# A change to a kernel

A Trainium2 kernel in raw Bass. Each change is traced through the code before it is run; then its result is given, and at the end why.

## The inputs

From the reference program:

~~~python
D_MODEL = 1024
BATCH = 1
SEQ = 512
DEPTH = 2
DEC_BATCH = 8
DEC_SEQ = 1
PAST_LEN = 4096
PAGE_SIZE = 128
MLA_HEADS = 8
Q_RANK = 384
KV_RANK = 256
NOPE_DIM = 64
ROPE_DIM = 32
V_DIM = 64
MLA_WIDTH = MLA_HEADS * V_DIM
ROPE_THETA = 10000.0
Q_BLOCK = 128
GMLP_GROUPS = 8
GMLP_CHUNK = 128
GMLP_WIDTH = 512
GMLP_GDIM = GMLP_WIDTH // GMLP_GROUPS
GLA_HEADS = 4
GLA_DK = 64
GLA_DV = 128
GLA_KW = GLA_HEADS * GLA_DK
GLA_VW = GLA_HEADS * GLA_DV
GLA_GATE_RANK = 16
GLA_TAU = 16.0
GLA_CHUNK = 64
N_BRANCH = 3
D_FF = ((8 * D_MODEL // 3 + 255) // 256) * 256
IN_SPLITS = (Q_RANK, KV_RANK, ROPE_DIM, GMLP_WIDTH, GMLP_WIDTH, GLA_KW, GLA_KW, GLA_VW,
             GLA_GATE_RANK, GLA_VW, N_BRANCH * D_MODEL)
D_IN = sum(IN_SPLITS)
kernel_name = 'hybrid_mla_gmlp_gla_decoder_step'
~~~

The reference program's inputs, by name, type and shape:

~~~text
x_prompt: float32 [1, 512, 1024]
x_sample: float32 [8, 1, 1024]
cache_ckv: float32 [2, 320, 128, 256]
cache_krope: float32 [2, 320, 128, 32]
state_gla: float32 [2, 8, 4, 64, 128]
page_table: int32 [8, 32]
g_mix: float32 [2, 1024]
w_in: float32 [2, 1024, 6320]
g_q: float32 [2, 384]
w_uq: float32 [2, 384, 8, 96]
g_kv: float32 [2, 256]
w_uk: float32 [2, 256, 8, 64]
w_uv: float32 [2, 256, 8, 64]
g_v: float32 [2, 512]
b_v: float32 [2, 512]
w_s: float32 [2, 8, 128, 128]
b_s: float32 [2, 8, 128]
w_a2: float32 [2, 16, 256]
b_a: float32 [2, 256]
g_gla: float32 [2, 128]
w_pa: float32 [2, 512, 1024]
w_pb: float32 [2, 512, 1024]
w_pc: float32 [2, 512, 1024]
w_o: float32 [2, 1024, 1024]
g_ffn: float32 [2, 1024]
w_gu: float32 [2, 1024, 5632]
w_down: float32 [2, 2816, 1024]
g_final: float32 [1024]
~~~

## The kernel

This version passes the check below. Parts that the changes do not touch are left out, as marked.

~~~python
import numpy as np
from contextlib import ExitStack
import concourse.bass as bass
from concourse import mybir
F32, F32R, BF16, I32 = mybir.dt.float32, mybir.dt.float32r, mybir.dt.bfloat16, mybir.dt.int32
ALU, ACT, AX = mybir.AluOpType, mybir.ActivationFunctionType, mybir.AxisListType
D, TP, TS, DEPTH, DEC = 1024, 512, 8, 2, 8
T, HT = TP + TS, (TP + TS) // 2
KD = D // 128
PAGE, NPG = 128, 32
H, QR, KVR, NOPE, ROPE = 8, 384, 256, 64, 32
GW, GH, GV = 512, 4, 128
DFF = 2816
KF = DFF // 128
C_Q, C_KV, C_KR, C_U, C_V = 0, 384, 640, 672, 1184
# ... lines 16 to 71 left out
def host_slab(name, v, l):
    def rows(w, k0, nk, cols):
# ... lines 74 to 76 left out
    if name in ("krA", "krB"):
        d = np.arange(32) if name == "krA" else (np.arange(32) + 16) % 32
        return rows(v["w_in"], 0, 8, C_KR + np.tile(d, 4))
    if name == "uv":
        return rows(v["w_uv"], 0, 2, block(0, 512))
    if name[:2] == "uk":
        return rows(v["w_uk"], 0, 2, block(128 * int(name[2])))
    if name[0] == "q":
# ... lines 85 to 87 left out
        return rows(v["w_uq"], 0, 3, 96 * h + np.concatenate(parts))
    if name[0] == "P":
        return rows(v[("w_pa", "w_pb", "w_pc")[int(name[1])]], 0, 4, block(128 * int(name[2])))
    if name[:2] == "wo":
        return rows(v["w_o"], 0, 8, block(128 * int(name[2])))
    if name[:2] in ("gt", "up"):
        return rows(v["w_gu"], 0, 8, block((DFF if name[:2] == "up" else 0) + 128 * int(name[2:])))
    if name[:2] == "dn":
        i = int(name[3])
        return rows(v["w_down"], 8 * i, min(8, KF - 8 * i), block(128 * int(name[2])))
    if name == "ga":
        c = C_GA
    elif name[:2] == "gv":
        c = C_GV + (2 * int(name[2]) + int(name[3])) * 128
    elif name[:2] == "gg":
        c = C_GG + (2 * int(name[2]) + int(name[3])) * 128
    elif name[:3] == "ckv":
        c = C_KV + int(name[3]) * 128
    elif name[:2] in ("cq", "gq", "gk"):
        c = {"cq": C_Q, "gq": C_GQ, "gk": C_GK}[name[:2]] + int(name[2]) * 128
    elif name[0] == "g":
# ... lines 109 to 111 left out
    return rows(v["w_in"], 0, 8, block(c))
# ... lines 113 to 175 left out
def plan():
    groups, slabs, narrow = [], [], set()
    def lin(*names):
        for n in names:
            groups.append(n)
            slabs.append((n, n))
    lin("ckv0")
    groups.append("n1")
    lin("ckv1", "krA")
    groups.append("nkv")
    lin("krB", "cq0", "cq1", "cq2")
    groups.extend(["nq", "v01", "v23", "smpT"])
    slabs.append(("uv", "v23"))
    def key(j):
        groups.append(f"k{j}")
        slabs.append((f"uk{j}", f"k{j}"))
    def scores(h):
        groups.extend([f"s{h}a", f"s{h}b"])
    lin("v0", "q0", "q1")
    key(0)
    lin("v1")
    scores(0)
    lin("q2", "v2")
    for h in range(8):
        if h < 7:
            scores(h + 1)
        if h:
            groups.append(f"o{h - 1}")
        groups.append(f"pt{h}a")
        if h in PROMPT_FILLERS:
            lin(PROMPT_FILLERS[h])
        else:
            groups.extend({4: ["bm"], 5: ["ql"], 7: ["bv", "Sn"]}[h])
        if h % 2 == 0 and h < 6:
            key((h + 2) // 2)
        groups.append(f"pt{h}b")
        if h + 3 < 8:
            lin(f"q{h + 3}")
    groups.extend(["K0", "o7"])
    wide = len(groups)
    for n, name in enumerate(KEY_FILLERS):
        lin(name)
        groups.extend(f"K{w // 4}" for w in range(KEY_START[n], KEY_START[n + 1]) if w % 4 == 0)
        if n == 2:
            groups.extend(["vt01", "vt23"])
        if n == 4:
            groups.extend([f"mx{i}" for i in range(4)])
    groups.extend(["at", "as"])
    lin("g10")
    groups.extend(["pn", "pt0n", "O"])
    for c in range(8):
        if c < 7:
            groups.append(f"pt{c + 1}n")
        if c == 2:
            groups.append("bb")
        lin(f"P1{c}")
# ... lines 232 to 238 stand in the diff
            (lin if name[0] in "gP" else groups.append)(name)
    groups.extend(["Kt0", "Kt1"])
    lin("P03")
    groups.extend(["U0", "U1"])
    lin("g05")
    groups.append("oc0")
    lin("P04")
    groups.extend(["no00", "no01", "oc1"])
    lin("g06")
    groups.extend(["no10", "no11"])
    lin("P05", "g07", "P06", "P07", "g20", "g21")
    for m in range(8):
        lin(f"P2{m}")
        if m < 6:
            lin(f"g2{m + 2}")
    lin(*[f"wo{m}" for m in range(8)])
    for f in range(KF):
        lin(f"gt{f}")
        if f == 0:
            groups.append("n2")
        lin(f"up{f}")
    for m in range(8):
        groups.append(f"dn{m}")
        slabs.extend((f"dn{m}{i}", f"dn{m}") for i in range(3))
    return groups, slabs, narrow
def prompt_banks(g):
    fixed = {"n1": [6, 7], "nq": [4, 5], "v01": [6, 7], "v23": [0, 1], "smpT": [5], "q0": [6, 7], "q1": [0, 1], "bm": [3, 4], "bv": [3, 4], "ql": [3, 4], "Sn": [0]}
    if g in fixed:
        return fixed[g]
    if len(g) == 2 and g[1].isdigit():
        return {"v": [3, 4], "u": [3, 4], "q": [6, 7], "k": [2], "o": [5]}.get(g[0])
    if len(g) == 3 and g[0] == "s" and g[1].isdigit():
        return {"a": [0, 1], "b": [2]}[g[2]]
    if g[:2] == "pt" and g[3] in "ab":
        return {"a": [6, 7], "b": [5]}[g[3]]
    return None
def places(groups, narrow):
    at, before, held, turn = {}, {}, {}, 0
    first, used = {}, [-3, -3, -2, -2, -4, -4, -1, -1]
    for n, g in enumerate(groups):
        if prompt_banks(g):
            banks = prompt_banks(g)
        elif g[0] == "K" and g[1].isdigit():
            banks = [6 + int(g[1:]) % 2]
        elif g == "O":
            banks = [7]
        elif g[:2] == "pt" and g[3:] == "n":
            banks = [6]
        elif g == "D0":
            banks = [6, 7]
        elif g in ("mx1", "mx3"):
            banks = [at[f"mx{int(g[2]) - 1}"] + 1]
        elif g[:2] in ("wo", "dn"):
            banks = [2 * (int(g[2]) % 3), 2 * (int(g[2]) % 3) + 1]
        elif g in narrow:
# ... lines 294 to 303 left out
        before[g] = sorted({held[b] for b in banks if b in held}, key=groups.index)
# ... lines 305 to 321 left out
def trunk(nc, a, known):
    groups, slabs, narrow = plan()
    first_bank, before, ahead = places(groups, narrow)
    si = {n: i for i, (n, _) in enumerate(slabs)}
    NS = len(slabs)
    stack = ExitStack()
    with stack:
# ... lines 329 to 361 left out
        brh, brl = {}, {}
        cursor[0] = x_at
        brh[1], brl[1] = sb("hbh", [128, 4, T], F32R), sb("hbl", [128, 4, T], F32R)
        cursor[0] = x_at
        brh[0], brl[0] = sb("hah", [128, 4, T], F32R), sb("hal", [128, 4, T], F32R)
# ... lines 367 to 420 left out
        wuvf = sb("wuvf", [128, 2, 512])
        Oacc, OT = sb("Oacc", [128, KVR]), sb("OT", [128, 2, 128])
# ... lines 423 to 436 left out
        pT.append(sb("pT1", [128, 4, 128]))
# ... lines 438 to 452 left out
        brh[2], brl[2] = sb("hch", [128, 4, T], F32R), sb("hcl", [128, 4, T], F32R)
# ... lines 454 to 485 left out
        Salls.append(sb("Sall1", [128, 5, 128]))
# ... lines 487 to 495 left out
        def bank(g, b=0):
            return PS[:, first_bank[g] + b, :]
# ... lines 498 to 502 left out
        def rows(w, l, k0, nk, c0, m):
# ... lines 504 to 527 left out
        def _(dve):
# ... lines 529 to 531 left out
            def weights(i):
                while split[0] <= min(max(S.layer, 0) * NS + i + AHEAD, DEPTH * NS - 1):
                    k = split[0]
                    n = slab_columns(slabs[k % NS][0])
                    s = k % RAW_RING
                    dve.wait_ge(*upto(f"whi {k}"))
                    dve.tensor_tensor(wl[s][:, 0:n], raw[s][:, 0:n], wh[k % W_RING][:, 0:n].bitcast(F32), ALU.subtract).then_inc(*mark("w_low_ready", f"wlo {k}"))
                    split[0] += 1
            def lo(name, pieces):
                dve.wait_ge(*upto(f"hi {name}"))
                for n, (dst, src, high) in enumerate(pieces):
                    ins = dve.tensor_tensor(dst, src, high.bitcast(F32), ALU.subtract)
                    if n == len(pieces) - 1:
                        ins.then_inc(*mark("low_ready", f"lo {name}"))
# ... lines 546 to 561 left out
            def normed(n, src, gain, dh, dl, prefix, place=None):
                pend = []
                for k in range(n):
# ... lines 565 to 570 left out
                    pend.append((k, y))
# ... lines 572 to 607 left out
            for l in range(DEPTH):
# ... lines 609 to 721 left out
                for h in range(8):
# ... lines 723 to 734 left out
                    elif h == 5:
                        latent_queries()
                    elif h == 7:
# ... lines 738 to 755 left out
                def spatial():
                    dve.wait_ge(*upto("u scaled"))
                    pend = []
                    for i in range(4):
# ... lines 760 to 769 left out
                        pend.append((i, y))
                        if len(pend) == 2 or i == 3:
                            for ii, yy in (pend if i == 3 else [pend.pop(0)]):
                                dve.wait_ge(*upto(f"y hb{ii}"))
                                lo(f"hb{ii}", [(brl[1][:, ii, :], yy[:, :], brh[1][:, ii, :])])
                for n, name in enumerate(KEY_FILLERS):
# ... lines 776 to 783 left out
                    elif name[:2] == "gq":
                        dve.wait_ge(*upto("ha kept"))
# ... lines 786 to 810 left out
                def gate(j, m):
                    dve.wait_ge(*upto(f"pe g{j}{m}"))
                    dve.wait_ge(*own())
                    if (j, m) == (1, 0):
                        dve.wait_ge(*upto("lo hb3"))
                    dve.tensor_tensor(halves(gsig[m % 2][:, :]), pair(f"g{j}{m}"), halves(rs[:, :]), ALU.mult).then_inc(*mark("gate_scaled", f"gate {j}{m}"))
# ... lines 817 to 868 left out
                            dve.wait_ge(*upto(f"read V{8 * c - 1}"))
                        evac(f"pt{c + 1}n", pT[(c + 1) % 2][:, :, :].rearrange("p a b -> p (a b)"), bank(f"pt{c + 1}n"))
                    if c == 1:
                        dve.wait_ge(*upto("softplus"))
                        dve.tensor_tensor(ztok[:, :, :], ztok[:, :, :], stok[:, :, :], ALU.subtract)
                        dve.tensor_tensor(zsm[:, 0, :], zsm[:, 0, :], zsm[:, 1, :], ALU.subtract).then_inc(*mark("value_ready", "lf"))
                    weights(si[f"P1{c}"])
                    if c == 5:
                        for p in range(2):
                            dve.wait_ge(*upto(f"free gq{p}"))
                            dve.wait_ge(*upto(f"free gk{p}"))
                        dve.wait_ge(*upto("free bb"))
                        dve.wait_ge(*upto("pe pt2n"))
                        for i in range(3):
                            difference(i)
                    if c == 6:
                        dve.wait_ge(*upto("pe pt6n"))
                        for i in range(2):
                            decayed(i)
                            difference(i + 3)
                    if c == 7:
                        for i in (2, 3):
                            decayed(i)
                            difference(i + 3)
                    merged(1, c)
                    weights(si[f"g1{c + 1}" if c < 7 else "g00"])
                gate(0, 0)
                dve.wait_ge(*upto("exps 7"))
                dve.tensor_reduce(rec[:, 0:1], lc[:, :], AX.X, ALU.add).then_inc(*mark("dve_step"))
                dve.wait_ge(*own())
                dve.reciprocal(rec[:, 1:2], rec[:, 0:1]).then_inc(*mark("dve_step"))
                dve.wait_ge(*own())
                dve.tensor_scalar(rec[:, 2:4], newm[:, 8:10], rec[:, 1:2], None, ALU.mult).then_inc(*mark("dve_step"))
                dve.wait_ge(*own())
                dve.wait_ge(*upto("pe O"))
                dve.tensor_scalar(Oacc[:, :], bank("O")[:, 0:256], rec[:, 2:3], None, ALU.mult).then_inc(*mark("dve_step"))
                dve.wait_ge(*own())
                dve.scalar_tensor_tensor(Oacc[:, :], bank("O")[:, 256:512], rec[:, 3:4], Oacc[:, :], ALU.mult, ALU.add).then_inc(*mark("dve_evac", "free O"))
                def sample_output():
                    dve.wait_ge(*upto("pe oh"))
                    src = bank("oh")[:, 0:64].rearrange("p (m e b) -> p e m b", e=2, b=8)
                    for e in range(2):
# ... lines 911 to 919 stand in the diff
                    dve.wait_ge(*upto(f"pe Us{p}"))
                    if p:
                        dve.wait_ge(*upto("out S1 0"))
                        dve.wait_ge(*upto("pe os0"))
                    for q in range(8):
                        ins = dve.scalar_tensor_tensor(S1[:, q, :], S0[:, q, :], efs[:, p, q:q + 1],
                                                       bank(f"Us{p}", q // 4)[:, 128 * (q % 4):128 * (q % 4) + 128],
                                                       ALU.mult, ALU.add)
                    ins.then_inc(*mark("dve_evac", f"free Us{p}"))
                def near(i):
                    p, n = i % 2, i // 2
                    dve.wait_ge(*upto(f"pe L{i}"))
                    dve.wait_ge(*upto(f"free L{i - 2}" if n else f"free D{p}"))
                    dve.copy_predicated(ATd[p][:, :, :, :], lev[:, n, :].bitcast(I32).unsqueeze(1).unsqueeze(1).broadcast_to([128, 2, 4, 32]),
                                        pair(f"L{i}", 128).rearrange("p a (c t) -> p a c t", c=4)).then_inc(*mark("dve_evac", f"free L{i}"))
                def gated(m):
                    weights(si[f"P0{m}"])
                    merged(0, m)
                dve.wait_ge(*upto("pe pt7n"))
                for p in range(2):
                    dve.wait_ge(*upto(f"pe D{p}"))
# ... lines 941 to 959 stand in the diff
                        weights(si["g02"])
                        gate(0, 2)
                    elif n == 3:
                        gated(1)
                        sample_state(1)
                    elif n == 4:
                        weights(si["g03"])
# ... lines 967 to 973 stand in the diff
                    evac(f"Kt{p}", kbts[p][:, :, :].rearrange("p a b -> p (a b)"), bank(f"Kt{p}"))
                gated(3)
                for p in range(2):
                    Sall = Salls[p]
                    dve.memset(Sall[:, 0, :], 0.0).then_inc(*mark("dve_step"))
                    dve.wait_ge(*upto("ebl"))
                    dve.wait_ge(*upto(f"pe U{p}"))
                    for c in range(4):
                        dve.wait_ge(*own())
                        ins = dve.scalar_tensor_tensor(Sall[:, c + 1, :], Sall[:, c, :], ebl[:, p, c:c + 1],
                                                       bank(f"U{p}")[:, 128 * c:128 * c + 128], ALU.mult, ALU.add)
                        if c < 3:
                            ins.then_inc(*mark("dve_step"))
                    ins.then_inc(*mark("dve_evac", f"free U{p}"))
                def head_variances(p):
                    for e in range(2):
                        dve.wait_ge(*upto(f"pe no{p}{e}"))
                        dve.tensor_scalar(halves(hv[e][:, :]), pair(f"no{p}{e}"), 1.0 / GV, 1e-6, ALU.mult, ALU.add).then_inc(*mark("var_ready", f"free no{p}{e}"))
                def head_roots(p):
                    for e in range(2):
                        dve.wait_ge(*upto(f"rs0 no{p}{e}"))
                        dve.scalar_tensor_tensor(hv[e][:, :], hv[e][:, :], -0.5, hr[e][:, :], ALU.mult, ALU.mult).then_inc(*mark("dve_step", f"half {p}{e}"))
                    for e in range(2):
                        dve.wait_ge(*upto(f"half {p}{e}"))
                        dve.tensor_tensor(hv[e][:, :], hv[e][:, :], hr[e][:, :], ALU.mult).then_inc(*mark("dve_step", f"square of root {p}{e}"))
                    for e in range(2):
                        dve.wait_ge(*upto(f"square of root {p}{e}"))
                        dve.scalar_tensor_tensor(hv[e][:, :], hv[e][:, :], 1.5, hr[e][:, :], ALU.add, ALU.mult).then_inc(*mark("dve_step", f"root {p}{e}"))
                def head_output(p, e):
                    y = ynext()
                    if p:
                        dve.wait_ge(*upto(f"lo hc0{e}"))
                    dve.wait_ge(*upto(f"root {p}{e}"))
                    dve.wait_ge(*upto(f"sq used {9 + 2 * p + e}"))
                    dve.scalar_tensor_tensor(y[:, :], gvs[p][:, e, :], gn[:, G_GLA:G_GLA + 1], hv[e][:, :], ALU.mult, ALU.mult).then_inc(*mark("dve_step"))
                    dve.wait_ge(*own())
                    dve.tensor_tensor(y[:, :], y[:, :], sgs[p][:, e, :], ALU.mult).then_inc(*mark("value_ready", f"y hc{p}{e}"))
                    return y
                def head_low(p, e, y):
                    lo(f"hc{p}{e}", [(brl[2][:, 2 * p + e, :], y[:, :], brh[2][:, 2 * p + e, :])])
                weights(si["g05"])
                gate(0, 5)
                gated(4)
# ... lines 1017 to 1037 stand in the diff
                    weights(si[f"g2{m}"])
                    gate(2, m)
                prev = None
                for m in range(8):
                    y = ynext()
                    weights(si[f"P2{m}"])
                    merged(2, m)
                    dve.tensor_tensor(y[:, :], macc[:, m, :], gtmp[:, :], ALU.add).then_inc(*mark("value_ready", f"y mix{m}"))
                    if m < 6:
                        weights(si[f"g2{m + 2}"])
                    if prev is not None:
                        lo(f"mix{m - 1}", [(ml[:, m - 1, :], prev[:, :], mh[:, m - 1, :])])
                    prev = y
                    if m < 6:
                        gate(2, m + 2)
                lo("mix7", [(ml[:, 7, :], prev[:, :], mh[:, 7, :])])
                dve.wait_ge(*upto("x back"))
                def gather(c, m):
                    if 2 <= m < 8:
                        dve.wait_ge(*upto(f"square {c}{m - 1}"))
                        dve.wait_ge(*own())
                        dve.tensor_tensor(rs[:, :], rs[:, :], sq[(m - 1) % 2][:, :], ALU.add).then_inc(*mark("squares_added", f"added {c}{m - 1}"))
                prev = None
                for m in range(8):
                    weights(si[f"wo{m}"])
                    gather("n2", m)
                    dve.wait_ge(*upto(f"pe wo{m}"))
                    dve.tensor_tensor(halves(xT[:, m, :]), pair(f"wo{m}"), halves(xT[:, m, :]), ALU.add).then_inc(*mark("dve_evac", f"free wo{m}"))
                    y = scaled_row(xT, m, G_FFN, "f", l)
                    if prev is not None:
                        lo(f"f{m - 1}", [(hl[:, m - 1, :], prev[:, :], hh[:, m - 1, :])])
                    prev = y
                lo("f7", [(hl[:, 7, :], prev[:, :], hh[:, 7, :])])
                prev = None
                for f in range(KF):
                    weights(si[f"gt{f}"])
                    if f == 0:
                        rsqrt("n2", D, 1e-6, rs)
                        dve.wait_ge(*upto("out S1 1"))
                    y = ynext()
                    dve.wait_ge(*upto(f"pe gt{f}"))
                    dve.wait_ge(*own())
                    dve.tensor_tensor(halves(fsig[f % 2][:, :]), pair(f"gt{f}"), halves(rs[:, :]), ALU.mult).then_inc(*mark("gate_scaled", f"scaled {f}"))
# ... lines 1081 to 1120 left out
        def _(act):
# ... lines 1122 to 1128 left out
            def weights(i):
                while split[0] <= min(max(S.layer, 0) * NS + i + AHEAD, DEPTH * NS - 1):
                    k = split[0]
                    act.wait_ge(*upto(f"raw {k}"))
                    if k >= W_RING:
                        wait_slab_used(act, "act", k - W_RING)
                    n = slab_columns(slabs[k % NS][0])
                    act.activation(wh[k % W_RING][:, 0:n], raw[k % RAW_RING][:, 0:n], ACT.Copy).then_inc(*mark("w_high_ready", f"whi {k}"))
                    split[0] += 1
                    load(k + RAW_RING - W_RING)
# ... lines 1139 to 1174 left out
            for l in range(DEPTH):
# ... lines 1176 to 1270 left out
                def gate(j, m):
                    weights(si[f"g{j}{m}"])
                    act.wait_ge(*upto(f"gate {j}{m}"))
                    act.activation(gsig[m % 2][:, :], gsig[m % 2][:, :], ACT.Sigmoid).then_inc(*mark("act_step", f"sig {j}{m}"))
# ... lines 1275 to 1279 left out
                for n, name in enumerate(KEY_FILLERS):
# ... lines 1281 to 1284 left out
                    if n == 5:
                        act.wait_ge(*upto("out vs"))
                        for i in range(4):
                            y = ynext()
                            hi(f"hb{i}", [(brh[1][:, i, :], y[:, :])], [f"y hb{i}"])
# ... lines 1290 to 1305 left out
                def decays(i):
                    p = i % 2
                    if i < 16:
                        act.wait_ge(*upto(f"D {i}"))
                        act.activation(dds[i % 3][:, :], dds[i % 3][:, :], ACT.Exp).then_inc(*mark("act_evac", f"E {i}"))
                    else:
                        act.wait_ge(*upto(f"z {i - 3}"))
                        act.activation(dds[i % 3][:, :], bts[p][:, :], ACT.Exp).then_inc(*mark("act_evac", f"E {i}"))
                for c in range(8):
# ... lines 1315 to 1322 left out
                    if c == 5:
                        for i in range(3):
                            decays(i)
                    if c == 6:
                        for i in (3, 4):
                            decays(i)
                    if c == 7:
# ... lines 1330 to 1332 left out
                        for i in (5, 6):
                            decays(i)
# ... lines 1335 to 1341 left out
                            ins = act.activation(ATs[p][h:h + 32, :, :, h + 32:h + 64], src[h:h + 32, :, :, h + 32:h + 64], ACT.Copy)
                    else:
                        ins = act.activation(ATs[p][0:64, :, :, 64:128], src[0:64, :, :, 64:128], ACT.Copy)
                    ins.then_inc(*mark("act_evac", f"free L{i}"))
                def collected(p):
                    act.wait_ge(*upto(f"free L{8 + p}"))
                    act.wait_ge(*upto("AT empty"))
                    for h in range(0, 128, 32):
                        ins = act.activation(ATs[p][h:h + 32, :, :, h:h + 32], ATd[p][h:h + 32, :, :, :], ACT.Copy)
                    ins.then_inc(*mark("act_step", f"near {p}"))
                def sample_read(p):
                    act.wait_ge(*upto(f"pe os{p}"))
                    for e in range(2):
                        ins = act.activation(gvs[p][:, e, TP:T], bank(f"os{p}", e)[:, 0:8], ACT.Copy)
                    ins.then_inc(*mark("act_evac", f"free os{p}"))
                def outputs(p):
                    act.wait_ge(*upto(f"pe oc{p}"))
                    for e in range(2):
                        ins = act.activation(gvs[p][:, e, 0:TP], bank(f"oc{p}", e), ACT.Copy)
                    ins.then_inc(*mark("act_evac", f"free oc{p}"))
                def head_squares(p):
                    act.wait_ge(*own())
                    for e in range(2):
                        square(gvs[p][:, e, :])
                def head_guesses(p):
                    for e in range(2):
                        act.wait_ge(*upto(f"free no{p}{e}"))
                        act.activation(hr[e][:, :], hv[e][:, :], ACT.Abs_reciprocal_sqrt).then_inc(*mark("rs0_ready", f"rs0 no{p}{e}"))
                def head_high(p):
                    for e in range(2):
                        y = ynext()
                        if (p, e) == (0, 0):
                            act.wait_ge(*upto("out smp"))
                            act.wait_ge(*upto("out S1 1"))
                        hi(f"hc{p}{e}", [(brh[2][:, 2 * p + e, :], y[:, :])], [f"y hc{p}{e}"])
                def sample_keys(p):
                    act.wait_ge(*upto(f"pe Ks{p}"))
                    if p:
                        act.wait_ge(*upto("pe Us0"))
                    act.activation(kvs[:, :, :].rearrange("p a b -> p (a b)"), bank(f"Ks{p}")[0:8, 0:384], ACT.Copy).then_inc(*mark("act_evac", f"free Ks{p}"))
                gate(0, 0)
                for p in range(2):
                    act.wait_ge(*upto(f"pe Vt{p}"))
# ... lines 1385 to 1401 stand in the diff
                    elif n == 4:
                        gate(0, 3)
                        sample_read(1)
                    elif n == 5:
# ... lines 1406 to 1414 stand in the diff
                gate(0, 5)
                outputs(0)
                head_squares(0)
                weights(si["P04"])
                head_guesses(0)
                outputs(1)
                head_squares(1)
                weights(si["g06"])
                head_high(0)
# ... lines 1424 to 1432 stand in the diff
                prev = None
                for m in range(8):
                    y = ynext()
                    weights(si[f"P2{m}"])
                    if prev is not None:
                        hi(f"mix{m - 1}", [(mh[:, m - 1, :], prev[:, :])], [f"y mix{m - 1}"])
                    prev = y
                    if m < 6:
                        gate(2, m + 2)
                hi("mix7", [(mh[:, 7, :], prev[:, :])], ["y mix7"])
                def row_square(c, m):
                    if m == 1 or m == 2:
                        act.wait_ge(*upto("pe no11" if c == "n2" else "pe n2"))
                    elif m:
                        act.wait_ge(*upto(f"added {c}{m - 2}"))
                    act.activation(sq[m % 2][:, :] if m else rs[:, :], xT[:, m, :], ACT.Square).then_inc(*mark("square_ready", f"square {c}{m}"))
                for m in range(9):
                    if m < 8:
                        weights(si[f"wo{m}"])
                    if m:
                        act.wait_ge(*upto(f"free wo{m - 1}"))
                        row_square("n2", m - 1)
                        y = ynext()
                        hi(f"f{m - 1}", [(hh[:, m - 1, :], y[:, :])], [f"y f{m - 1}"])
                prev = None
                for f in range(KF):
                    weights(si[f"gt{f}"])
                    if f == 0:
                        rs_guess("n2")
                        act.wait_ge(*upto("out S1 1"))
                    y = ynext()
                    if prev is not None:
                        hi(f"ff{f - 1}", [(fh[:, f - 1, :], prev[:, :])], [f"y ff{f - 1}"])
                    prev = y
                    act.wait_ge(*upto(f"scaled {f}"))
                    act.activation(fsig[f % 2][:, :], fsig[f % 2][:, :], ACT.Silu).then_inc(*mark("act_step", f"silu {f}"))
                    weights(si[f"up{f}"])
                hi(f"ff{KF - 1}", [(fh[:, KF - 1, :], prev[:, :])], [f"y ff{KF - 1}"])
                for m in range(9):
                    if m < 8:
                        for i in range(3):
                            weights(si[f"dn{m}{i}"])
# ... lines 1475 to 1483 left out
        def _(pe):
# ... lines 1485 to 1550 left out
            for l in range(DEPTH):
# ... lines 1552 to 1674 left out
                for h in range(8):
# ... lines 1676 to 1682 left out
                    elif h == 4:
# ... lines 1684 to 1688 left out
                    elif h == 5:
# ... lines 1690 to 1785 left out
                ins.then_inc(*mark("group_ready", "pe at"))
                begin("as")
                for p in range(2):
                    ins = pe.matmul(bank("as")[:, 8 * p:8 * p + 8], wa2[:, 128 * p:128 * p + 128], ga[:, TP:T], start=True, stop=True)
                ins.then_inc(*mark("group_ready", "pe as"))
                linear("g10", ["g10"], hh, hl)
                begin("pn")
                pe.wait_ge(*upto("exps n"))
                turn(bank("pn")[0:8, 0:128], sn8[:, :]).then_inc(*mark("group_ready", "pe pn"))
                turn_scores(0)
                begin("O")
                pe.wait_ge(*upto("free pn"))
                for bj in range(4):
                    r = slice(32 * bj, 32 * bj + 32)
                    pe.matmul(bank("O")[r, :].rearrange("p (g r) -> p g r", g=2), pTn[:, r],
                              smp[:, 0:256].unsqueeze(1).broadcast_to([8, 2, 256]), start=True, stop=False)
                for c in range(8):
                    if c < 7:
                        turn_scores(c + 1)
                    values(4 * c)
                    values(4 * c + 1)
                    if c == 2:
                        begin("bb")
                        pe.wait_ge(*upto("lf"))
                        for p in range(2):
                            for n in range(4):
                                ins = pe.matmul(bank("bb", p)[:, 128 * n:128 * n + 128], ztok[:, n, 128 * p:128 * p + 128], tri[:, :], start=True, stop=True)
                        ins.then_inc(*mark("group_ready", "pe bb"))
                    pe.wait_ge(*upto("lo hb3"))
                    linear(f"P1{c}", [f"P1{c}"], brh[1], brl[1])
                    values(4 * c + 2)
                    if c < 7:
                        values(4 * c + 3)
                        linear(f"g1{c + 1}", [f"g1{c + 1}"], hh, hl)
                    else:
                        linear("g00", ["g00"], hh, hl)
                        values(4 * c + 3)
                def gate(j, m):
                    linear(f"g{j}{m}", [f"g{j}{m}"], hh, hl)
                def branch(j, m):
                    pe.wait_ge(*upto("lo ysm" if j == 0 else "lo hc11"))
                    linear(f"P{j}{m}", [f"P{j}{m}"], brh[j], brl[j])
                def sample_output():
# ... lines 1829 to 1839 stand in the diff
                    L = LEVELS[i // 2]
                    begin(f"L{i}")
                    pe.wait_ge(*upto(f"z {i}"))
                    for c in range(4):
                        for h in range(0, 128, max(32, 2 * L)):
                            for e in range(2):
                                r, t = slice(64 * e, 64 * e + 64), 128 * c + h
                                if L < 32:
                                    ins = pe.matmul(bank(f"L{i}", e)[h:h + 32, 32 * c:32 * c + 32], z[r, t:t + 32], z[r, t:t + 32], start=True, stop=True)
                                else:
                                    ins = pe.matmul(bank(f"L{i}", e)[h:h + L, t + L:t + 2 * L], z[r, t:t + L], z[r, t + L:t + 2 * L], start=True, stop=True)
                    ins.then_inc(*mark("group_ready", f"pe L{i}"))
                def sample_keys(p):
                    begin(f"Ks{p}")
                    turn(bank(f"Ks{p}")[0:8, 0:128], gks[p][:, TP:T])
                    for e in range(2):
                        ins = turn(bank(f"Ks{p}")[0:8, 128 + 128 * e:256 + 128 * e], gvs[p][:, e, TP:T])
                    ins.then_inc(*mark("group_ready", f"pe Ks{p}"))
                def sample_update(p):
                    begin(f"Us{p}")
                    pe.wait_ge(*upto(f"Vsel {p}"))
                    for e in range(2):
                        r = slice(64 * e, 64 * e + 64)
                        for b in range(2):
                            ins = pe.matmul(bank(f"Us{p}", b)[r, :], kvs[:, 0, r],
                                            Vsel[:, e, 4 * b:4 * b + 4, :].rearrange("p a b -> p (a b)"), start=True, stop=True)
                    ins.then_inc(*mark("group_ready", f"pe Us{p}"))
                def sample_read(p):
                    begin(f"os{p}")
                    pe.wait_ge(*upto(f"free Us{p}"))
                    for e in range(2):
                        r = slice(64 * e, 64 * e + 64)
                        for q in range(8):
                            ins = pe.matmul(bank(f"os{p}", e)[:, q:q + 1], S1[r, q, :], gqs[p][r, TP + q:TP + q + 1], start=True, stop=True)
                    ins.then_inc(*mark("group_ready", f"pe os{p}"))
                def outputs(p):
                    begin(f"oc{p}")
                    pe.wait_ge(*upto(f"free U{p}"))
                    pe.wait_ge(*upto(f"near {p}"))
                    pe.wait_ge(*upto(f"free L{12 + p}"))
                    for e in range(2):
                        r = slice(64 * e, 64 * e + 64)
                        for c in range(4):
                            t = slice(128 * c, 128 * c + 128)
                            ins = pe.matmul(bank(f"oc{p}", e)[:, t], Vts[p][:, c, e, :], ATs[p][:, e, c, :], start=True, stop=c == 0)
                            if c:
                                ins = pe.matmul(bank(f"oc{p}", e)[:, t], Salls[p][r, c, :], zzs[p][r, t], start=False, stop=True)
                    ins.then_inc(*mark("group_ready", f"pe oc{p}"))
                for p in range(2):
                    begin(f"Vt{p}")
                    for c in range(4):
                        for e in range(2):
                            ins = turn(bank(f"Vt{p}", c // 2)[:, 256 * (c % 2) + 128 * e:256 * (c % 2) + 128 * e + 128],
                                       gvs[p][:, e, 128 * c:128 * c + 128])
                    ins.then_inc(*mark("group_ready", f"pe Vt{p}"))
                for p in range(2):
                    begin(f"D{p}")
                    for c in range(4):
                        for h in range(0, 128, 32):
                            for e in range(2):
                                r, t = slice(64 * e, 64 * e + 64), slice(128 * c + h, 128 * c + h + 32)
                                ins = pe.matmul(bank(f"D{p}", e)[h:h + 32, 32 * c:32 * c + 32], gks[p][r, t], gqs[p][r, t], start=True, stop=True)
                    ins.then_inc(*mark("group_ready", f"pe D{p}"))
                begin("Ot")
                pe.wait_ge(*upto("free O"))
# ... lines 1905 to 1917 stand in the diff
                    elif n == 2:
                        sample_keys(1)
                        gate(0, 2)
                        sample_read(0)
                    elif n == 3:
                        branch(0, 1)
                        sample_update(1)
                    elif n == 4:
                        gate(0, 3)
                        sample_read(1)
                    elif n == 5:
                        branch(0, 2)
                    else:
                        gate(0, 4)
                for p in range(2):
                    begin(f"Kt{p}")
                    pe.wait_ge(*upto(f"z {14 + p}"))
                    for c in range(4):
                        ins = turn(bank(f"Kt{p}")[:, 128 * c:128 * c + 128], zzs[2 + p][:, 128 * c:128 * c + 128])
                    ins.then_inc(*mark("group_ready", f"pe Kt{p}"))
                branch(0, 3)
                for p in range(2):
                    begin(f"U{p}")
                    pe.wait_ge(*upto(f"free Kt{p}"))
                    pe.wait_ge(*upto(f"free Vt{p}"))
                    for e in range(2):
                        r = slice(64 * e, 64 * e + 64)
                        for c in range(4):
                            ins = pe.matmul(bank(f"U{p}")[r, 128 * c:128 * c + 128], kbts[p][:, c, r], Vts[p][:, c, e, :], start=True, stop=True)
                    ins.then_inc(*mark("group_ready", f"pe U{p}"))
                gate(0, 5)
                outputs(0)
                branch(0, 4)
                sums("no00", 1)
                sums("no01", 1)
                outputs(1)
                gate(0, 6)
                sums("no10", 1)
                sums("no11", 1)
                branch(0, 5)
                gate(0, 7)
                branch(0, 6)
# ... lines 1960 to 1980 left out
        def _(sp):
# ... lines 1982 to 1994 left out
            for l in range(DEPTH):
# ... lines 1996 to 2027 left out
                for i in range(16):
# ... lines 2029 to 2032 left out
                    if i == 3:
                        sp.wait_ge(*upto("free o7"))
                        sp.dma_start(wa2[:, :], a["w_a2"][bass.ds(l, 1), :, :].rearrange("a r c -> r (a c)")).then_inc(*mark("wa2_loaded", "ld wa2", 16))
                        sp.dma_start(a["ha_keep"], oa[:, :, :]).then_inc(*mark("ha_kept", "ha kept", 16))
                        sp.dma_start(wuvf[:, :, :], a["w_uv"][bass.ds(l, 1), :, :].rearrange("a (k p) m -> p (a k) m", p=128)).then_inc(*mark("wuvf_loaded", "ld wuvf", 16))
# ... lines 2038 to 2058 left out
                sp.dma_start(brl[0][:, :, 0:TP].bitcast(F32), a["ha_keep"]).then_inc(*mark("ha_back", "ha back", 16))
# ... lines 2060 to 2078 left out
        def _(pool):
            S.enter(-1)
            pool.wait_ge(*upto("pages clamped"))
            for l in range(DEPTH):
# ... lines 2083 to 2116 left out
                for p in range(2):
                    pool.wait_ge(*upto(f"free Ks{p}"))
                    if p:
                        pool.wait_ge(*upto("pe Us0"))
# ... lines 2121 to 2125 left out
                pool.wait_ge(*upto("pe Us1"))
# ... lines 2127 to 2166 left out
~~~

## The check

Each version is built for the chip and then run in the instruction-level simulator with its race detector on. The run must end, and the outputs must be finite and agree with the reference within bounds. A version can fail by a data race, a semaphore race, a deadlock, NaN or inf, wrong values, a read of memory that it has not written, or a refusal by the build. The simulator fills memory that was never written with NaN and refuses most reads of bytes that still belong to an earlier tile. The race detector takes semaphore waits and drains, with what follows from them, as order. Queue order serves between TensorE's matmuls and transposes, except in the row-tile case below; on another engine it does not order a compute instruction's write after an earlier compute instruction's read, whatever the distance. It also counts as data races, when nothing orders them, two engines on one PSUM bank and 32-partition quadrant, reads included; two matmuls from different row tiles of one tiling mode into one bank and quadrant; and two Pool instructions in which different Q7 cores both read or both write the same 16 partitions, the cores being counted from each operand's start partition. A wait on an engine's compute instruction covers its earlier compute instructions. Most reads of SBUF or PSUM bytes last written under another tensor's name are refused, padding included.

## Change 1, to the kernel above

~~~diff
--- before.py
+++ after.py
@@ -232,7 +232,8 @@
         lin(f"g1{c + 1}" if c < 7 else "g00")
     narrow.update(groups[wide:])
     groups.extend(["Vt0", "Vt1", "D0", "D1", "Ot"])
-    between = (["oh", "Ks0", "g01"], ["P00", "Us0"], ["Ks1", "g02", "os0"], ["P01", "Us1"], ["g03", "os1"], ["P02"], ["g04"])
+    lin("g01")
+    between = (["oh", "Ks0"], ["P00", "Us0"], ["Ks1", "g02", "os0"], ["P01", "Us1"], ["g03", "os1"], ["P02"], ["g04"])
     for n, names in enumerate(between):
         groups.extend([f"L{2 * n}", f"L{2 * n + 1}"])
         for name in names:
@@ -911,9 +912,6 @@
                         r = slice(64 * e, 64 * e + 64)
                         ins = dve.tensor_copy(ysm[r, :, :], src[r, e, :, :])
                     ins.then_inc(*mark("dve_evac", "free oh"))
-                    for k in range(2):
-                        rows = brl[0][:, 2 * k:2 * k + 2, 0:TP]
-                        lo(f"ha{k}", [(rows, rows.bitcast(F32), brh[0][:, 2 * k:2 * k + 2, 0:TP])])
                     lo("ysm", [(brl[0][:, :, TP:T], ysm[:, :, :], brh[0][:, :, TP:T])])
                 def sample_state(p):
                     dve.wait_ge(*upto(f"S0 {p}"))
@@ -941,19 +939,22 @@
                     dve.tensor_tensor(ATd[p][:, :, :, :], pair(f"D{p}", 128).rearrange("p a (c t) -> p a c t", c=4),
                                       lev[:, 5, :].unsqueeze(1).unsqueeze(1).broadcast_to([128, 2, 4, 32]), ALU.mult).then_inc(*mark("dve_evac", f"free D{p}"))
                 evac("Ot", OT[:, :, :].rearrange("p a b -> p (a b)"), bank("Ot")[:, 0:256])
+                weights(si["g01"])
+                for k in range(2):
+                    rows = brl[0][:, 2 * k:2 * k + 2, 0:TP]
+                    lo(f"ha{k}", [(rows, rows.bitcast(F32), brh[0][:, 2 * k:2 * k + 2, 0:TP])])
+                gate(0, 1)
                 for n in range(7):
                     if n < 5:
                         near(2 * n)
                         near(2 * n + 1)
+                    if n == 0:
+                        sample_output()
                     for i in (2 * n + 4, 2 * n + 5):
                         decayed(i)
                         if i + 3 < 16:
                             difference(i + 3)
-                    if n == 0:
-                        sample_output()
-                        weights(si["g01"])
-                        gate(0, 1)
-                    elif n == 1:
+                    if n == 1:
                         gated(0)
                         sample_state(0)
                     elif n == 2:
@@ -967,7 +968,7 @@
                         gate(0, 3)
                     elif n == 5:
                         gated(2)
-                    else:
+                    elif n == 6:
                         weights(si["g04"])
                         gate(0, 4)
                 for p in range(2):
@@ -1017,21 +1018,20 @@
                 head_variances(0)
                 weights(si["g06"])
                 head_roots(0)
+                gate(0, 6)
                 ys = [head_output(0, e) for e in range(2)]
                 for e in range(2):
                     head_low(0, e, ys[e])
-                gate(0, 6)
                 weights(si["P05"])
                 head_variances(1)
                 merged(0, 5)
                 weights(si["g07"])
                 head_roots(1)
-                ys = [head_output(1, 0)]
+                ys = [head_output(1, e) for e in range(2)]
                 gate(0, 7)
-                weights(si["P06"])
-                ys.append(head_output(1, 1))
                 for e in range(2):
                     head_low(1, e, ys[e])
+                weights(si["P06"])
                 gated(6)
                 gated(7)
                 for m in range(2):
@@ -1385,17 +1385,17 @@
                     act.activation(Vts[p][:, :, :, :].rearrange("p (a c) v w -> p a (c v w)", a=2), pair(f"Vt{p}", 512), ACT.Copy).then_inc(*mark("act_evac", f"free Vt{p}"))
                 for n in range(7):
                     weights(si[("g01", "P00", "g02", "P01", "g03", "P02", "g04")[n]])
-                    for i in (2 * n + 7, 2 * n + 8):
-                        if i < 18:
-                            decays(i)
                     if n == 0:
                         for k in range(2):
                             rows = brl[0][:, 2 * k:2 * k + 2, 0:TP].bitcast(F32)
                             hi(f"ha{k}", [(brh[0][:, 2 * k:2 * k + 2, 0:TP], rows)], ["ha back"])
+                        gate(0, 1)
                         hi("ysm", [(brh[0][:, :, TP:T], ysm[:, :, :])], ["free oh"])
                         sample_keys(0)
-                        gate(0, 1)
-                    elif n == 2:
+                    for i in (2 * n + 7, 2 * n + 8):
+                        if i < 18:
+                            decays(i)
+                    if n == 2:
                         sample_keys(1)
                         gate(0, 2)
                         sample_read(0)
@@ -1406,9 +1406,9 @@
                         far(10)
                         far(11)
                     elif n == 6:
-                        gate(0, 4)
                         far(12)
                         far(13)
+                        gate(0, 4)
                 for p in range(2):
                     collected(p)
                 weights(si["P03"])
@@ -1424,9 +1424,10 @@
                 gate(0, 6)
                 weights(si["P05"])
                 head_guesses(1)
+                weights(si["g07"])
+                head_high(1)
                 gate(0, 7)
                 weights(si["P06"])
-                head_high(1)
                 weights(si["P07"])
                 gate(2, 0)
                 gate(2, 1)
@@ -1829,11 +1830,11 @@
                     begin("oh")
                     pe.wait_ge(*upto("free Ot"))
                     pe.wait_ge(*upto("ld wuvf"))
-                    for h in range(8):
+                    for m in range(4):
                         for k in range(2):
-                            x = OT[:, k, :].rearrange("p (j r) -> p r j", j=4)[:, h:16:8, :]
-                            ins = pe.matmul(bank("oh")[:, 8 * h:8 * h + 8].rearrange("p (g j) -> p g j", g=2),
-                                            wuvf[:, k, 128 * (h // 2):128 * (h // 2) + 128], x, start=k == 0, stop=k == 1)
+                            x = OT[:, k, :].rearrange("p (j x g h) -> p x h g j", j=4, x=2, g=2)[:, 0, 2 * m:2 * m + 2, :, :]
+                            ins = pe.matmul(bank("oh")[:, 16 * m:16 * m + 16].rearrange("p (e g j) -> p e g j", e=2, g=2),
+                                            wuvf[:, k, 128 * m:128 * m + 128], x, start=k == 0, stop=k == 1)
                     ins.then_inc(*mark("group_ready", "pe oh"))
                 def level(i):
                     p, z = i % 2, zzs[i % 4]
@@ -1905,13 +1906,13 @@
                 for k in range(2):
                     ins = turn(bank("Ot")[:, 128 * k:128 * k + 128], Oacc[:, 128 * k:128 * k + 128])
                 ins.then_inc(*mark("group_ready", "pe Ot"))
+                gate(0, 1)
                 for n in range(7):
                     level(2 * n)
                     level(2 * n + 1)
                     if n == 0:
                         sample_output()
                         sample_keys(0)
-                        gate(0, 1)
                     elif n == 1:
                         branch(0, 0)
                         sample_update(0)
~~~

### Trace

1. The hunks in order.
 - `plan`: `lin("g01")` goes before `between`. Group order becomes Ot, g01, L0, L1, oh, Ks0, L2, and so on. PSUM places after Ot shift.
 - DVE `sample_output`: the two `lo(f"ha{k}")` calls leave.
 - DVE main loop: after `evac("Ot")` come `weights(g01)`, `lo ha0`, `lo ha1`, `gate(0, 1)`. `sample_output()` now runs before `decayed(4)`. The chain becomes `if n == 1` ... `elif n == 6`.
 - DVE tail: `gate(0, 6)` precedes `head_output(0, e)`. Both `head_output(1, e)` precede `gate(0, 7)`. `weights(P06)` follows `head_low(1, e)`.
 - ACT n = 0: hi ha, gate 01, hi ysm, Ks0 copy, then `decays(7)`, `decays(8)`.
 - ACT n = 6: `far(12)`, `far(13)`, then gate 04.
 - ACT tail: `weights(g07)` and `head_high(1)` precede gate 07.
 - PE `sample_output`: 8 matmuls of N = 16 replace 16 of N = 8.
 - PE: `gate(0, 1)` comes right after Ot.

2. Do plan and issue orders agree? PE issues Vt0, Vt1, D0, D1, Ot, g01, L0, L1, oh, Ks0, L2, L3, P00, Us0. The plan gives the same list. Slabs were g00, g01, P00 and remain so. `narrow.update(groups[wide:])` ran before g01 was appended in both versions, so its status is unchanged. The allocator body is partly left out. The printed `before[g]` takes the last holders of whichever banks were chosen.

3. New oh addresses. The old column of `x` was 32j + r with r = h + 8g. The new split `(j x g h)` has h = 8, so the column is 32j + 16x + 8g + h. With x = 0 and h = 2m + e, the column is 32j + 8g + 2m + e. For m = 3, e = 1, g = 1, j = 3 this is 96 + 8 + 7 = 111. The old form with h = 7 gives r = 15 and 96 + 15 = 111. The output column is 16m + 8e + 4g + j, and the old one was 8(2m + e) + 4g + j. They match. The last column is 63, inside `bank("oh")[:, 0:64]`.

4. Is that operand legal? It is one partition dim plus free dims 2, 2, 4 with steps 1, 8, 32. The Trainium skill's SBUF page describes a 4-D tensor layout, and the free dims number three. The stationary slice `128 * m` equals the old `128 * (h // 2)`. For each m, k = 0 starts and k = 1 stops before the next m starts. The PSUM page says that a start clears bits and not data, so finished columns survive.

5. Names and readers for ha. SP's DMA writes `brl[0]` columns 0:TP. ACT `hi ha` waits for "ha back" and writes `brh[0]`. DVE `lo` waits for `hi ha{k}`, then rewrites `brl[0]` in place. Relative order of the low marks remains ha0, ha1, ysm, so PE's `upto("lo ysm")` still covers the ha lows.

6. Could the earlier `hi ha` overwrite something live? hah and hal start at `x_at`, as hbh and hbl do. The sizes are 2 x 4 x 520 x 4 = 16640 bytes, which is 8 x 520 x 4, the size of an xT. The last hb reader is P17, and "ha back" writes over hbl itself. SP's wait before that DMA is left out. P17's last reads of hbh and hbl belong to one linear group, so a wait that makes the DMA safe serves for brh also.

7. Could "ha back" now form a cycle? DVE stands at `lo ha0` before `near(0)`, and ACT stands at `hi ha0` before `decays(7)`. A cycle needs SP, before this DMA, to wait for L0, oh or z4 work. Those SP lines are left out; nothing printed shows such a wait. This is a residual risk.

8. Start-up of gate 01. PE g01 needs its weight lows: DVE runs `weights(si["g01"])` before `gate(0, 1)`, and ACT runs its own before hi ha. Possible earlier bank holders are Vt (ACT frees them before this loop), D0, D1 and Ot (DVE frees them before), or older groups. PE does not need L0 for it. DVE then scales into `gsig[1]`, whose last reader was `merged(1, 7)`, and `dve.wait_ge(*own())` stands in front of the write.

9. Round n = 0. DVE: near(0), near(1), then "pe oh". PE has z 0 and z 1 from `decayed` at c = 6, so L0 and L1 issue, then oh. DVE copies ysm and marks "free oh". ACT, past gate 01, does hi ysm. DVE does lo ysm, then `decayed(4)`, `difference(7)`, `decayed(5)`, `difference(8)`. E 4 was produced at c = 6, E 5 and E 6 at c = 7, so no wait there needs the delayed `decays(7)`. ACT waits "pe Ks0": its possible bank holders L0, L1, oh, g01 are all freed without ACT's later work. Then D 7 and D 8 arrive.

10. Round n = 1. DVE near(2) needs L2. PE reaches it after Ks0, and z 2 exists. `decayed(6)` uses E 6 and `decayed(7)` uses E 7, which ACT issues at the end of n = 0. DVE has marked D 7 before. No circle here.

11. Round n = 6. PE does L12, L13, g04. z 12 and z 13 come from DVE n = 4. ACT frees L12 and L13 before waiting on gate 04, which removes a dependence. DVE's chain at n = 0 now matches no branch, and `elif n == 6` still catches the last trip.

12. Tail, gate 06. Does DVE `gate(0, 6)` wait on something behind itself? PE g06 follows P04, no00, no01, oc1. DVE has finished `gated(4)` and `head_variances(0)`. ACT frees oc1 before `head_high(0)`. So g06 can start. `gsig[0]` was last read by `merged(0, 4)`, and the own wait after `root 01` covers it. ACT then waits "y hc00", which DVE issues after gate 06.

13. Is hv safe when `head_variances(1)` rewrites it? Its last readers are `head_output(0, e)`. `head_low(0, e)` waits `hi hc0e`, which follows "y hc0e". That closes the write after read despite the removed gate between. hr is rewritten by ACT after "free no1e", which DVE marks after `head_roots(0)`.

14. Tail, gate 07. ACT runs guesses(1), `weights(g07)`, then head_high(1). DVE runs merged(0, 5), `weights(g07)`, roots(1), both outputs, and gate 07. PE P05 and g07 need neither hc1 low. ACT's hi hc1 needs only the y marks, already issued. DVE's lows wait for hi, which no longer sits behind gate 07. `gsig[1]` was last read by merged(0, 5). Is a y slot overrun? Two y were also outstanding for p = 0, and `lo hc0{e}` is awaited before each p = 1 write. The order of `ynext` calls is hc00, hc01, hc10, hc11 on both engines.

15. P06 weights. ACT reaches the call `weights(si["P06"])` after gate 07, and DVE after the lows. PE needs P06 only after g07, so neither waits on P06 work.

16. Weighing. No fault follows from the printed lines. The riskiest new access is the early `lo ha` before `near(0)`. It is closed by `dve.wait_ge(*upto(f"hi {name}"))` together with ACT's "ha back" wait. What remains is SP's unprinted order (a deadlock) and shifted banks. The forecast is a pass.

Verdict before the run: it passes the check (chance of passing: 84 in 100).

### Result

The version passed the check. It also gave the right result on a Trainium2 chip.

## Why change 1 passed

A near version deadlocked:

~~~text
DeadlockException: Deadlock detected!
simulate(): machine quiescent with 49 timeline(s) still parked — deadlock:
  core 0 I-11501: parked on SemWait { wait: SyncWait { sync_type: semaphore, id: 109, ant_name: Some("w_low_ready"), wait_mode: sem_ge_imm, wait_value: Some(73), wait_reg: None }, receive_overhead_ns: 29 }
  core 0 I-1
~~~

From that version to this one:

~~~diff
--- before.py
+++ after.py
@@ -1425,4 +1425,5 @@
                 weights(si["P05"])
                 head_guesses(1)
+                weights(si["g07"])
                 head_high(1)
                 gate(0, 7)
@@ -1832,5 +1833,5 @@
                     for m in range(4):
                         for k in range(2):
-                            x = OT[:, k, :].rearrange("p (j g h) -> p h g j", j=4, g=2)[:, 2 * m:2 * m + 2, :, :]
+                            x = OT[:, k, :].rearrange("p (j x g h) -> p x h g j", j=4, x=2, g=2)[:, 0, 2 * m:2 * m + 2, :, :]
                             ins = pe.matmul(bank("oh")[:, 16 * m:16 * m + 16].rearrange("p (e g j) -> p e g j", e=2, g=2),
                                             wuvf[:, k, 128 * m:128 * m + 128], x, start=k == 0, stop=k == 1)
~~~

The easiest place to break is the ACT tail, where `head_high(1)` now stands before `gate(0, 7)`. ACT's `gate` begins with `weights(si[f"g{j}{m}"])`, so the move would also push the high weight splits still to be made in that call, up to g07 plus `AHEAD`, behind `head_high(1)`. The added `weights(si["g07"])` in front of it keeps them early.

Without that line, the near version closes a circle. ACT in `head_high(1)` waits for "y hc10". DVE marks it in `head_output(1, 0)`, after `weights(si["g07"])`. That call waits on `dve.wait_ge(*upto(f"whi {k}"))` for the slabs up to g07 plus `AHEAD`. ACT writes the last of those in its own `weights(si["g07"])`, which is behind the wait for "y hc10". Neither engine can move.

The other line that differs is a separate fault. The near split `(j g h)` leaves h = 16, so it reads column 32j + 16g + 2m + e of `OT` in place of 32j + 8g + 2m + e, which is wrong for g = 1. It changes no wait, so it has no part in the deadlock.

The message fits. A waiter is parked on `w_low_ready` at 73, the semaphore DVE raises for each "wlo" split. The waiter is likely a TensorE instruction needing low weights, but the message does not name it, nor the slab behind 73.

In this version ACT makes those splits first. DVE passes its weights call, `head_roots(1)` and both `head_output(1, e)`, and ACT's waits are met. The rule comes from the code: each engine runs its stream in order, so a split that DVE awaits must stand on ACT before ACT waits for DVE's later work.

The trace in hindsight. The forecast was right.

Step 14 decided it, only in part. It lists ACT's `weights(g07)` before head_high(1) and sees that the y marks come after DVE's own weights call. It never states that DVE's call waits for "whi" from ACT, the circle the added line prevents. Step 3 rightly settles the other line that differs, by matching the columns of `x`. Step 16 names the early `lo ha` as the riskiest access, while the near version broke in the tail.

Step 7 left SP's order before "ha back" open, and step 2 the bank choice; steps 6 and 7 rested on left-out waits. The pass settles those doubts for the simulator, and the chip gave the right result too.

To carry over. When a call that waits for another engine's result moves ahead of a gate, list the weight splits hidden inside that gate. Check that each split the other engine awaits before producing that result is still issued first.
